# A change to a kernel

A Trainium2 kernel in raw Bass. Each change is traced through the code before it is run; then its result is given, and at the end why.

## The inputs

From the reference program:

~~~python
D_MODEL = 1024
BATCH = 1
SEQ = 1024
DEPTH = 2
N_ATTN_HEADS = 4
QK_NOPE_DIM = 128
QK_ROPE_DIM = 64
QK_HEAD_DIM = QK_NOPE_DIM + QK_ROPE_DIM
V_HEAD_DIM = 128
Q_RANK = 256
KV_RANK = 128
ATTN_WIDTH = N_ATTN_HEADS * V_HEAD_DIM
ROPE_THETA = 10000.0
Q_BLOCK = 128
CONV_CH = 512
CONV_WIDTH = 31
CONV_PAD = CONV_WIDTH // 2
D_MIX = ATTN_WIDTH + CONV_CH
IN_WIDTH = Q_RANK + KV_RANK + QK_ROPE_DIM + 2 * CONV_CH
N_EXPERTS = 16
CAPACITY_FACTOR = 2
EXPERT_FF = 1024
N_MOD = 6
EPS = 1e-6
DEPTH_2 = 1
HG_HEADS = 4
HG_KDIM = 128
HG_VDIM = 128
HG_WIDTH = HG_HEADS * HG_KDIM
CHUNK = 32
LRU_WIDTH = 512
LRU_BLOCKS = 8
LRU_BLOCK_DIM = LRU_WIDTH // LRU_BLOCKS
CONV_WIDTH_2 = 4
LRU_C = 8.0
D_MIX_2 = HG_WIDTH + LRU_WIDTH
D_IN = 4 * HG_WIDTH + 2 * LRU_WIDTH
D_FF = -(-8 * D_MODEL // (3 * 256)) * 256
_drawn_inputs = setup_inputs
def setup_inputs(seed=0):
    out = dict(first_inputs(seed))
    for name, value in second_inputs(seed + 1).items():
        if name != "x":
            out[name + "_2"] = value
    return out
def setup_inputs(seed=0):
    import zlib
    import numpy as np
    out = dict(_drawn_inputs(seed))
    spreads = {}
    factors = {'norm1_g': 4.03,
     'b_ada': 3.274,
     'q_latent_g': 8.0,
     'kv_latent_g': 4.405,
     'q_head_g': 8.0,
     'k_head_g': 8.0,
     'conv_b': 6.992,
     'conv_norm_g': 3.014,
     'conv_norm_b': 8.0,
     'norm2_g': 2.926,
     'mix_norm_w_2': 3.621,
     'hg_norm_w_2': 24.519,
     'lru_ba_2': 47.559,
     'lru_bx_2': 29.464,
     'ffn_norm_w_2': 13.245,
     'final_norm_w_2': 7.475,
     'conv_b_2': 4.688}
    for name, (base, spread) in spreads.items():
        noise = np.random.default_rng([zlib.crc32(name.encode()), seed]).standard_normal(out[name].shape)
        drawn = base * np.exp(spread * noise) if base else spread * noise
        out[name] = __import__('jax').numpy.asarray(drawn.astype(out[name].dtype))
    for name, factor in factors.items():
        out[name] = (out[name] * factor).astype(out[name].dtype)
    return out
~~~

## The kernel

This version passes the check below. Parts that the changes do not touch are left out, as marked.

~~~python
from contextlib import ExitStack, contextmanager
import numpy as np
import concourse.bass as bass
from concourse import mybir
F32 = mybir.dt.float32
F32R = mybir.dt.float32r
I32 = mybir.dt.int32
U32 = mybir.dt.uint32
ALU = mybir.AluOpType
ACT = mybir.ActivationFunctionType
AX = mybir.AxisListType
P = 128
S = 1024
# ... lines 14 to 44 left out
PARTS = 4
# ... lines 46 to 50 left out
LO_BUFS = 3
# ... lines 52 to 54 left out
CPB = P // CHUNK
# ... lines 56 to 61 left out
PRODUCTS = (("a11", 0), ("s1", 2), ("s2", 1), ("a12", 0), ("s3", 1), ("a22", 3), ("s4", 2))
# ... lines 63 to 97 left out
    def wait(self, n=None):
# ... lines 99 to 102 left out
def build(nc, A):
    sem_names = {}
    with ExitStack() as top:
# ... lines 106 to 120 left out
                    def _(pool):
                        own = sorted(sem_names[name].num for name in sem_names if name not in before)
                        for name in ("ex_gathered", "ex_scattered"):
                            if name in sem_names and name not in before:
                                pool.dma_reset(range(sem_names[name].num, sem_names[name].num + 1))
                        first = 0
                        for at in range(1, len(own) + 1):
                            if at == len(own) or own[at] != own[at - 1] + 1:
                                pool.sem_clear(range(own[first], own[at - 1] + 1))
                                first = at
# ... lines 131 to 195 left out
                    def _(sp):
                        def load(at):
                            c, n = order[at]
                            rows = A["w_ada"][c * DT + 2 * n:c * DT + 2 * n + 2]
                            sp.dma_start(ada_w[at][:], rows.rearrange("k p m -> p k m")).then_inc(ada_in[at], 16)
                        sp.dma_start(pos_i[:], A["positions"].to_broadcast((P, S))).then_inc(small_in, 16)
                        sp.dma_start(const[:], A["consts"][:, 0:CC["flip"][0]]).then_inc(small_in, 16)
                        sp.dma_start(c_col[:], A["c_cols"]).then_inc(small_in, 16)
                        sp.dma_start(x[:], A["x_t"].rearrange("(k p) s -> p k s", p=P)).then_inc(x_in, 16)
                        for at in range(ADA_RING):
                            load(at)
                        sp.dma_start(flip[:], A["consts"][:, CC["flip"][0]:N_CONST]).then_inc(more_in, 16)
                        sp.dma_start(b_ada[:].rearrange("p l n j -> p (l n j)"), A["b_ada_cols"]).then_inc(more_in, 16)
                        sp.dma_start(scols[:], A["second_cols"]).then_inc(more_in, 16)
                        sp.dma_start(lcols[:], A["layer_cols"][0]).then_inc(next_in, 16)
                        load_first(sp, A["w_in"], 0).then_inc(next_in, 16)
                        sp.wait_ge(next_in, 32)
                    @block.gpsimd
                    def _(pool):
                        pool.memset(mod_rows[:], 0.0).then_inc(zeroed, 1)
                        pool.memset(zero_row[:], 0.0).then_inc(zeroed, 1)
# ... lines 217 to 238 left out
                    def _(act):
                        act.wait_ge(small_in, 48)
                        act.activation(c_act[:], c_col[:], ACT.Silu).then_inc(c_ready, 1)
                        act.wait_ge(c_ready, 1)
                        act.wait_ge(x_in, 16)
                        for k in range(DT):
                            act.activation(x_sq[k][:], x[:, k, :], ACT.Square).then_inc(sq_done, 1)
                        act.wait_ge(tables_red, 2)
                        act.activation(sin[:], red[:, 0, :], ACT.Sin).then_inc(tables, 1)
                        act.activation(cos[:], red[:, 1, :], ACT.Sin).then_inc(tables, 1)
                        act.wait_ge(summed, 1)
                        act.activation(root[:], psum[:, 0, 0:TB], ACT.Sqrt, bias=EPS, scale=1.0 / D).then_inc(rooted, 1)
                        act.wait_ge(spread_done, 1)
                        act.copy(sq_sum[:], banks(2)).then_inc(copied, 1)
                        act.wait_ge(zeroed, 1)
                        for c in (1, 0):
                            act.wait_ge(multiplied, 2 - c)
                            act.copy(mod_rows[64 * c:64 * c + 1, :], mod_row(c, 0)).then_inc(rows_taken, 1)
# ... lines 257 to 378 left out
        def products(pe, out, w_hi, w_lo, x_hi, x_lo, first, last):
            for n, (wt, xt) in enumerate(((w_hi, x_hi), (w_hi, x_lo), (w_lo, x_hi))):
# ... lines 381 to 384 left out
        def half_products(pe, out, half, terms):
            for k, (w_hi, w_lo, x_hi, x_lo) in enumerate(terms):
                for n, (wt, xt) in enumerate(((w_hi, x_hi), (w_hi, x_lo), (w_lo, x_hi))):
# ... lines 388 to 470 left out
        def project(l, lcols, modl, gain, lc, shift, lat, y, mix, q):
            with ExitStack() as ctx:
# ... lines 473 to 486 left out
                with nc.Block() as block:
                    @block.sync
                    def _(sp):
                        tiles = tile_of(A["w_in"])
                        stream_tiles(sp, lambda n: tiles(n + l * IN_TILES), w, IN_TILES // 2)
                        for b in range(2):
                            sp.wait_ge(w["split"][b], 2 * pairs + 1)
                        for name, at in (("w_uq", q["w_uq"]), ("w_uk", q["w_k"])):
                            sp.dma_start(at, A[name][bass.ds(l, 1)].rearrange("a p n -> p (a n)")).then_inc(next_in, 16)
                        sp.wait_ge(next_in, 32)
                    @block.gpsimd
                    def _(pool):
                        pool.memset(y[:, :, 0:PAD], 0.0).then_inc(padded, 1)
                        pool.memset(y[:, :, PAD + S:YW], 0.0).then_inc(padded, 1)
                        split_lo_tiles(pool, w, IN_TILES // 2)
# ... lines 502 to 608 left out
                    def _(pe):
# ... lines 610 to 616 left out
                        def sums(i, rows):
# ... lines 618 to 627 left out
                        sums(0, (sq[:, 0, :],))
# ... lines 629 to 633 left out
                        sums(1, (sq[:, 1, :], sq[:, 0, :]))
# ... lines 635 to 674 left out
                    def _(sp):
                        sp.dma_start(w_v, A["w_uv"][bass.ds(l, 1)].rearrange("a p n -> p (a n)")).then_inc(w_in, 16)
                        with sp.Fori(0, TB) as i:
                            sp.dma_start(moe_rows[bass.ds(i * P, P), :], zero_row[:]).then_inc(zeroed, 16)
                        for pair in range(HEADS // 2):
                            sp.wait_ge(roped, pair + 2)
                            load_rope(sp, q, pair, slice(0, P), rope_loaded)
                        for pair in range(HEADS // 2):
                            sp.wait_ge(rope_loaded[pair], 64)
                        sp.wait_ge(zeroed, 16 * TB)
                    @block.gpsimd
                    def _(pool):
                        for pair in range(HEADS // 2):
                            two = slice(2 * pair, 2 * pair + 2)
                            pool.wait_ge(raw_done, n_k + 2 + 2 * pair + 2)
                            pool.tensor_copy(q["qs_hi"][:, two, :], q_nope[:, two, 0:P]).then_inc(staged[pair], 1)
                            pool.wait_ge(rope_loaded[pair], 64)
                            pool.tensor_copy(q["qs_rope_hi"][:, two, :], q["qs_rope"][:, two, :]).then_inc(staged[pair], 1)
                            pool.wait_ge(staged[pair], 2)
                            pool.tensor_tensor(q["qs_lo"][:, two, :], q_nope[:, two, 0:P], q["qs_hi"][:, two, :].bitcast(F32),
                                               ALU.subtract).then_inc(staged[pair], 1)
                            pool.tensor_tensor(q["qs_rope_lo"][:, two, :], q["qs_rope"][:, two, :], q["qs_rope_hi"][:, two, :].bitcast(F32),
                                               ALU.subtract).then_inc(staged[pair], 1)
# ... lines 698 to 937 left out
                    def _(sp):
                        sp.dma_start(first_out_tile(), tile_of(A["w_out"])(l * DT)).then_inc(next_in, 16)
                        with sp.Fori(0, last_blk) as blk:
                            nxt = blk + 1
                            for pair in range(HEADS // 2):
                                sp.wait_ge(staged[pair], 4 * blk + 4)
                                load_rope(sp, q, pair, bass.ds(nxt * P, P), rope_loaded)
                        for pair in range(HEADS // 2):
                            sp.wait_ge(rope_loaded[pair], 64 * last_blk)
                        sp.wait_ge(next_in, 16)
# ... lines 948 to 1116 left out
        def conv_norm_and_mix(l, lc, mix, gate, modl):
            with ExitStack() as ctx:
# ... lines 1119 to 1123 left out
                w_hi, w_lo = ([sb(f"lo_{n}{b}", [P, DT, P], F32R, ctx) for b in range(LO_BUFS)] for n in ("hi", "lo"))
                mix_hi, mix_lo = (sb(f"lo_mix_{n}", [P, DT, S], F32R, ctx) for n in ("hi", "lo"))
                names = ("sq", "added", "scaled", "silu", "hi", "lo", "sq_done",
                         "sq_added", "w_hi", "w_lo", "w_used", "x_added")
# ... lines 1128 to 1130 left out
                def raw_of(n):
                    return raw[n % LO_BUFS] if n else first_out_tile()
# ... lines 1133 to 1146 left out
                with nc.Block() as block:
                    @block.sync
                    def _(sp):
                        def load_tile(n):
                            if n > LO_BUFS:
                                sp.wait_ge(lo_split, n - LO_BUFS + 1)
                            sp.dma_start(raw_of(n), tiles(n + l * DT)).then_inc(w_in[n % LO_BUFS], 16)
# ... lines 1154 to 1174 left out
                    def _(pe):
# ... lines 1176 to 1178 left out
                        def take(n, k):
                            b = n % LO_BUFS
                            return products(pe, tile_banks[b], w_hi[b][:, k, :], w_lo[b][:, k, :], mix_hi[:, k, :], mix_lo[:, k, :],
# ... lines 1182 to 1210 left out
                        for half in range(2):
                            half_products(pe, tile_banks[b] + half, half, [(w_hi[b][:, k, :], w_lo[b][:, k, :], mix_hi[:, k, :], mix_lo[:, k, :])
# ... lines 1213 to 1216 left out
                    def _(dve):
# ... lines 1218 to 1221 left out
                        def split_low(n):
                            b = n % LO_BUFS
                            dve.wait_ge(hi_split, n + 1)
                            dve.tensor_tensor(w_lo[b][:], raw_of(n), w_hi[b][:].bitcast(F32), ALU.subtract).then_inc(lo_split, 1)
# ... lines 1226 to 1292 left out
                    def _(act):
                        def split_high(n):
# ... lines 1295 to 1299 left out
                            act.copy(w_hi[b][:], raw_of(n)).then_inc(hi_split, 1)
# ... lines 1301 to 1345 left out
                    def _(sp):
                        def x_back_in():
                            sp.wait_ge(lo_done, DT // 2)
                            back(sp, 0, DT // 2).then_inc(x_back, 16)
                        back(sp, DT // 2, DT).then_inc(x_back, 16)
                        stream_tiles(sp, tiles, w, DT // 2, x_back_in)
                        for b in range(2):
                            sp.wait_ge(w["split"][b], 2 * (DT // 2) + 1)
                            sp.dma_start(w["raw"][b][:], tile_of(A["w_gate_up"])(b)).then_inc(next_in[b], 16)
                        for b in range(2):
                            sp.wait_ge(next_in[b], 16)
                    @block.gpsimd
                    def _(pool):
                        pool.wait_ge(next_in[0], 16)
                        pool.wait_ge(w["done"][0], DT // 2 + 1)
                        pool.tensor_scalar(w["hi"][0][:], w["raw"][0][:], 1.0, None, ALU.mult).then_inc(next_hi, 1)
                        pool.wait_ge(next_hi, 1)
                        pool.tensor_tensor(w["lo"][0][:], w["raw"][0][:], w["hi"][0][:].bitcast(F32), ALU.subtract).then_inc(next_lo, 1)
# ... lines 1364 to 1389 left out
                    def _(pe):
                        linear(pe, lambda k: mix_hi[:, k, :], lambda k: mix_lo[:, k, :], DT, w, DT // 2, lo_done)
# ... lines 1392 to 1417 left out
        def experts_part(l, lc, modl, gain, shift, gate):
            with ExitStack() as ctx:
# ... lines 1420 to 1422 left out
                with ExitStack() as running:
# ... lines 1424 to 1427 left out
                    w_hi, w_lo = sem("ex_w_hi"), sem("ex_w_lo")
                    pieces = (expert_pieces(l), raw, hi, lo, loaded, w_hi, w_lo)
                    route(l, lc, modl, gain, shift, slots, slot_gate, token, pieces)
                    run_experts(l, slots, slot_gate, token, gate, pieces)
        def load_ahead(sp, e, j, pieces):
            load_piece, raw, _, _, loaded, _, w_lo = pieces
            split = sp.snap(sp.to_reg(PIECES * e + j + 1))
            sp.wait_ge(w_lo, 1)
            sp.wait_ge(w_lo, split)
            ahead = j + RAW
            load_piece(sp, raw[j % RAW], e + ahead // PIECES, ahead % PIECES).then_inc(loaded[j % RAW], 16)
        def route(l, lc, modl, gain, shift, slots, slot_gate, token, pieces):
            load_piece, raw, hi, lo, loaded, w_hi, w_lo = pieces
# ... lines 1441 to 1626 left out
        def run_experts(l, slots, slot_gate, token, gate, pieces):
            _, raw, hi, lo, loaded, w_hi, w_lo = pieces
            with ExitStack() as ctx:
# ... lines 1630 to 1651 left out
                sums = [raw[i][:].rearrange("p (t a) m -> p t (a m)", t=2) for i in range(PARTS)]
# ... lines 1653 to 1663 left out
                with nc.Block() as block:
                    @block.sync
                    def _(sp):
                        sp.wait_ge(gathered, 16)
                        sp.dma_start(lcols[:], A["layer_cols"][bass.ds((l + 1) % DEPTH, 1)].rearrange("a p n -> p (a n)")).then_inc(next_in, 16)
                        for j in range(PIECES):
                            load_ahead(sp, 0, j, pieces)
                        sp.dma_start(token_row[:], A["token_row"].to_broadcast((P, S))).then_inc(row_in, 16)
                        with sp.Fori(1, last) as e:
                            for j in range(PIECES):
                                load_ahead(sp, e, j, pieces)
                        for j in range(PIECES - RAW):
                            load_ahead(sp, last, j, pieces)
                        sp.wait_ge(scattered, 16 * last)
                        for i in range(PARTS):
                            sp.wait_ge(w_lo, PIECES * last + PIECES - RAW + i + 1)
                            sp.dma_start(sums[i], moe_rows[2 * i * P:2 * (i + 1) * P, :].rearrange("(t p) m -> p t m", p=P)).then_inc(
                                sums_in[i], 16)
                        sp.wait_ge(w_lo, PIECES * EXPERTS)
                        load_first(sp, A["w_in"], (l + 1) * IN_TILES).then_inc(next_in, 16)
                        sp.wait_ge(next_in, 32)
# ... lines 1685 to 1713 left out
                    def _(pe):
# ... lines 1715 to 1725 left out
                        def take(e, j, steps):
                            pe.wait_ge(w_lo, PIECES * e + j + 1)
# ... lines 1728 to 1755 left out
                        def sum_rows(n):
                            if n >= len(sum_banks):
                                pe.wait_ge(x_added, n - len(sum_banks) + 1)
                            for t in range(TB):
                                if n == 0 and t % 2 == 0:
                                    pe.wait_ge(sums_in[t // 2], 16)
                                pe.matmul(banks(sum_banks[n % 3])[:, t * P:(t + 1) * P], sums[t // 2][:, t % 2, n * P:(n + 1) * P], ident,
# ... lines 1763 to 1858 left out
                    def _(dve):
                        def split_lo(e, j):
                            dve.wait_ge(w_hi, PIECES * e + j + 1)
                            dve.tensor_tensor(lo[j % PARTS][:], raw[j % RAW][:], hi[j % PARTS][:].bitcast(F32), ALU.subtract).then_inc(w_lo, 1)
# ... lines 1863 to 1922 left out
        def second(out):
            def s2(name):
                return scols[:, SC[name][0]:SC[name][1]]
            with ExitStack() as outer:
                parts = {n: [sb(f"w2_{n}{b}", [P, DT, P], F32R, outer) for b in range(2)] for n in ("hi", "lo")}
                with ExitStack() as ctx:
                    mix = sb("mix2", [P, DT, S], F32, ctx)
                    lru = x[:, 0:LT, :]
                    with ExitStack() as before:
# ... lines 1932 to 1934 left out
                        project2(mix, qfg, xc, lru, v, kd, last, parts, s2)
                        mixers(qfg, v, kd, last, parts, s2)
                    x_saved, gained = [sem(f"ff_x_saved{i}") for i in range(2)], sem("ff_gained")
                    mix_out("so", tile_of(A["w_out_2"]), lambda k: lru[:, k, :] if k < LT else mix[:, k, :], parts,
                            lambda sp, a, b: sp.dma_start(x[:, a:b, :], x_rows[a * P:b * P, :].rearrange("(k p) s -> p k s", p=P)),
                            s2("ffn_norm"), x_saved, gained)
                feed_forward(s2("ffn_norm"), parts, x_saved, gained)
            final_norm(out, s2("final"))
# ... lines 1943 to 1954 left out
        def project2(mix, qfg, xc, lru, v, kd, last, parts, s2):
            q, f, g = (qfg[:, i, :, :] for i in range(3))
            with ExitStack() as ctx:
                xn_hi, xn_lo = (sb("xn_" + n, [P, DT, S], F32R, ctx) for n in ("hi", "lo"))
                w = split_tensors("p2", DT, ctx, parts)
                scale, gain = sq_sum, s2("mix_norm")
# ... lines 1961 to 1981 left out
                with nc.Block() as block:
                    @block.sync
                    def _(sp):
                        tiles = tile_of(A["w_in"])
                        stream_tiles(sp, lambda n: tiles(n + DEPTH * IN_TILES), w, n_pairs, lambda: sp.dma_start(
                            x_rows.rearrange("(k p) s -> p k s", p=P), x[:]).then_inc(x_out, 16))
                        sp.wait_ge(x_out, 16)
                    @block.gpsimd
                    def _(pool):
                        pool.memset(reset, 1.0).then_inc(reset_done, 1)
                        pool.wait_ge(reset_done, 1)
                        pool.memset(reset.rearrange("p (c t) -> p c t", t=CHUNK)[:, :, 0:1], 0.0).then_inc(reset_done, 1)
                        split_tiles(pool, w, n_pairs)
                    @block.tensor
                    def _(pe):
                        def gate_products(j):
                            pe.wait_ge(conv, LTAPS * (j + 1))
                            if j == 0:
                                pe.wait_ge(w_in, 64)
                            for n, wt in enumerate((w_a, w_x)):
                                if j > 0:
                                    pe.wait_ge(gates, 2 * j - 1 + n)
                                for half in range(2):
                                    mm = pe.matmul(bank(gate_banks[n] + half), wt[:, j, :], xc[:, j, half_of(half)], start=True, stop=True)
                                mm.then_inc(prod, 1)
                        linear(pe, lambda k: xn_hi[:, k, :], lambda k: xn_lo[:, k, :], DT, w, n_pairs, lo_done,
                               after=[(x_pair + 1 + j, lambda j=j: gate_products(j)) for j in range(LT)])
                    @block.scalar
                    def _(act):
# ... lines 2011 to 2022 left out
                        def recurrence(j):
# ... lines 2024 to 2027 left out
                            act.activation(r, banks(gate_banks[0]), ACT.Sigmoid, bias=s2("ba")[:, one]).then_inc(gates, 1)
                            act.wait_ge(prod, 2 * j + 2)
                            act.activation(ig, banks(gate_banks[1]), ACT.Sigmoid, bias=s2("bx")[:, one]).then_inc(gates, 1)
# ... lines 2031 to 2068 left out
                    def _(dve):
# ... lines 2070 to 2075 left out
                        dve.tensor_tensor(lb[:, 0, :], s2("lb0"), s2("lb1"), ALU.subtract).then_inc(lbs, 1)
# ... lines 2077 to 2080 left out
                        la = s2("lru_a")
# ... lines 2082 to 2095 left out
                        def sums(h):
# ... lines 2097 to 2117 left out
                        def convolve(j):
                            cw, cb = s2("conv_w"), s2("conv_b")
# ... lines 2120 to 2165 left out
                        sums(0)
                        sums(1)
# ... lines 2168 to 2172 left out
                        sums(2)
                        evict(HG + 3)
                        sums(3)
# ... lines 2176 to 2199 left out
        def mixers(qfg, v, kd, last, parts, s2):
            q, ks, g = (qfg[:, i, :, :] for i in range(3))
            out = kd
            with ExitStack() as ctx:
# ... lines 2204 to 2212 left out
                names = ("ones", "init", "factors", "first_staged", "staged", "scores", "masked", "ke_turned", "v_turned", "ke_copied",
                         "v_copied", "update", "state", "outs", "squared", "sums", "logged", "inverted", "gated", "normed", "next_in", "next_hi", "next_lo")
                (ones_done, init, factors, first_staged, staged, scores, masked, ke_turned, v_turned, ke_copied, v_copied, update,
                 state_done, outs, squared, sums, logged, inverted, gated, normed, next_in, next_hi,
# ... lines 2217 to 2249 left out
                with nc.Block() as block:
                    @block.sync
                    def _(sp):
                        load_first(sp, A["w_out_2"], 0).then_inc(next_in, 16)
                        sp.wait_ge(next_in, 16)
                    @block.gpsimd
                    def _(pool):
                        pool.memset(factor[:], 1.0).then_inc(ones_done, 1)
                        for h in range(HG):
                            pool.tensor_copy(causal[:, h, :], cc("causal")).then_inc(init, 1)
                        pool.memset(sc_t[:], 0.0).then_inc(init, 1)
                        pool.wait_ge(factors, 9)
                        for t in range(1, TB):
                            if t >= 2:
                                pool.wait_ge(ke_turned, t - 1)
                                pool.wait_ge(scores, t - 1)
                                pool.wait_ge(outs, t - 1)
                            stage(pool, t, staged)
                    @block.tensor
                    def _(pe):
# ... lines 2270 to 2310 left out
                        def row_of_sums(t):
# ... lines 2312 to 2314 left out
                            pe.matmul(bank(sum_bank), ones, sq[:, t % 2, :], start=True, stop=True).then_inc(sums, 1)
# ... lines 2316 to 2345 left out
                    def _(act):
# ... lines 2347 to 2354 left out
                        def square(t):
                            act.wait_ge(outs, t + 1)
                            if t >= 2:
                                act.wait_ge(sums, t - 1)
                            act.activation(sq[:, t % 2, :], bank(out_banks[t % 2]), ACT.Square).then_inc(squared, 1)
                        def invert(t):
                            row = rstd[:, t % 2, :, :].rearrange("p h m -> p (h m)")
                            act.wait_ge(sums, t + 1)
# ... lines 2363 to 2380 left out
                    def _(dve):
# ... lines 2382 to 2399 left out
                        def gate(t):
                            dve.wait_ge(squared, t + 1)
                            dve.scalar_tensor_tensor(out=out[:, :, block_of(t)], in0=heads_of(out_banks[t % 2]), scalar=s2("hg_norm"),
# ... lines 2403 to 2411 left out
                        s0, s1, s2_, s3 = (from_start[:, :, :, c] for c in range(CPB))
# ... lines 2413 to 2419 left out
                        fs.inc(dve.tensor_copy(s1, l0))
                        fs.inc(dve.tensor_tensor(s2_, l0, l1, ALU.mult))
                        fs.wait()
                        fs.inc(dve.tensor_tensor(s3, s2_, l2, ALU.mult))
                        fs.wait()
                        fs.inc(dve.tensor_tensor(block_last[:], s3, l3, ALU.mult))
# ... lines 2426 to 2448 left out
        def feed_forward(gain, parts, x_saved, gained):
            kts = [DT // 2] * FFT + [kt for kt in DOWN_CHUNKS for _ in range(DT // 2)]
            n_units, n_products = len(kts), len(PRODUCTS)
# ... lines 2452 to 2455 left out
            lo_of = {"s1": 1, "s2": 2, "a1": 3, "a22": 4, "s34": 5}
            first_lo_of = {"a1": 1, "s1": 2, "s2": 3, "a22": 4, "s34": 5}
            sum_of = {"s1": 1, "s2": 2, "s4": 3, "s3": 4}
            t_of = {"t1": 1, "t2": 2, "t3": 3, "t4": 4}
            n_pairs = FFT // 2
            with ExitStack() as ctx:
                blocks = sb("ff_blocks", [P, n_products, 2, DT // 2, HALF], F32R, ctx)
                more = {n: sb(f"ff_a_{n}", [P, 3 * DT // 2, P], F32R, ctx) for n in ("hi", "lo")}
                s12 = sb("ff_s12", [P, 2, HALF], F32, ctx)
# ... lines 2465 to 2475 left out
                names = ("last_sq", "x_hi", "x_lo", "t_made", "prod", "p1", "ev", "dn", "sums", "w_hi", "w_lo", "silu1", "silu2",
                         "t_sum", "b_hi", "b_lo", "sq_done", "sq_added")
                (last_sq, x_hi, x_lo, t_made, prod, p1_done, ev_done, dn_done, sums, w_hi, w_lo, silu1, silu2, t_sum, b_hi, b_lo,
                 sq_done, sq_added) = [sem("ff_" + n) for n in names]
                raw_in = [sem(f"ff_raw_in{b}") for b in range(2)]
# ... lines 2481 to 2485 left out
                def a_part(part, name, kt):
                    if name in ("a1", "a11", "a12"):
                        at = {"a1": slice(0, 2 * kt), "a11": slice(0, kt), "a12": slice(kt, 2 * kt)}[name]
                        return parts[part][0][:, at, :]
                    if name in ("s1", "a22"):
                        at = 0 if name == "s1" else DT // 2
                        return parts[part][1][:, at:at + kt, :]
                    at = {"s2": slice(0, kt), "s34": slice(DT // 2, DT // 2 + 2 * kt), "s4": slice(DT // 2, DT // 2 + kt),
                          "s3": slice(DT // 2 + kt, DT // 2 + 2 * kt)}[name]
# ... lines 2495 to 2497 left out
                def raw_block(n, first, count=1):
                    width = kts[n] * P
                    return raw[n % 2][:, first * width:(first + count) * width]
                def raw_of(n, name):
                    if name in ("s1", "s2"):
                        return s12[:, 0 if name == "s1" else 1, 0:kts[n] * P]
                    return {"a1": raw_block(n, 0, 2), "s34": raw_block(n, 1, 2), "a22": raw_block(n, 3)}[name]
# ... lines 2505 to 2519 left out
                def lo_at(n, name):
                    return len(lo_of) * n + (lo_of if n else first_lo_of)[name]
                def sum_at(n, name):
                    return len(sum_of) * n + sum_of[name]
# ... lines 2524 to 2529 left out
                with nc.Block() as block:
                    @block.sync
                    def _(sp):
                        def load_raw(n):
                            if n >= 2:
                                sp.wait_ge(w_lo, lo_at(n - 2, "s34"))
                            if n < FFT:
                                sp.dma_start(raw[n % 2].rearrange("p (b n) -> p b n", b=2), A["w_gate_up"][2 * n:2 * n + 2].rearrange(
                                    "b p n -> p b n")).then_inc(raw_in[n % 2], 16)
                            else:
                                sp.dma_start(raw_block(n, 0, 4), A["w_down_2"][n - FFT, :, 0:4 * kts[n] * P]).then_inc(raw_in[n % 2], 16)
# ... lines 2541 to 2565 left out
                        load_x(0)
                        late = period_blocks(n)
                        stored(n_products * DOWN_CHUNKS[0] - 1)
                        load_slot(0, n, 0)
                        load_raw(n + 2)
                        load_slot(1, n, 1)
                        store_block(late[0])
                        store_block(late[1])
                        load_slot(2, n, 2)
                        load_slot(3, n, 2)
                        store_block(late[2])
                        load_slot(4, n, 3)
                        store_block(late[3])
                        load_slot(5, n, 4)
                        load_slot(6, n, 5)
                        n = FFT
                        load_raw(n + 2)
                        for g in period_blocks(n):
                            store_block(g)
                        load_x(1)
                        stored(n_products * sum(DOWN_CHUNKS[:2]) - 1)
                        load_slot(7, FFT - 1, 5)
                        load_slot(8, FFT - 1, 6)
                        stored(n_products * n_pairs - 1)
                        load_x(2)
                        load_x(3)
                        for n in range(FFT + 1, n_units):
                            if n + 2 < n_units:
                                load_raw(n + 2)
                            chunk, o = divmod(n - FFT, DT // 2)
                            if o == DT // 2 - 1:
                                for i in range(n_products):
# ... lines 2598 to 2603 stand in the diff
                            kt, name, out = kts[n], PRODUCTS[i][0], bank(4 * (n % 2) + PRODUCTS[i][1])
                            high, low = a_part("hi", name, kt), a_part("lo", name, kt)
                            fresh = i in (0, 1, 2, 5)
                            for k in range(kt):
                                if ready is not None:
                                    ready(k)
                                for j, (wt, xt) in enumerate(((high, block_hi), (high, block_lo), (low, block_hi))):
                                    mm = pe.matmul(out, wt[:, k, :], xt(k), start=fresh and k == 0 and j == 0, stop=k == kt - 1 and j == 2,
                                                   skip_group_check=True)
                            mm.then_inc(prod, 1)
                        def unit(n):
                            def x_ready(i):
                                def ready(k):
                                    if k % 2 == 0:
                                        pe.wait_ge(x_lo, 2 * i + k // 2 + 1)
                                return ready
                            for i in range(n_products):
                                if i == 0 and n >= FFT + 2:
                                    pe.wait_ge(dn_done, dn_at(n - 2, "x12"))
                                elif i == 0 and n >= 2:
                                    pe.wait_ge(ev_done, ev_at(n - 2, "g2"))
                                if i == 0 and n == 1:
                                    pe.wait_ge(before["logged"], 2)
                                if i == 0 and n > 0:
                                    pe.wait_ge(w_lo, lo_at(n, "a1"))
                                if i in (1, 2) and n == 0:
                                    pe.wait_ge(w_lo, lo_at(0, "s1" if i == 1 else "s2"))
                                if i == 4:
                                    pe.wait_ge(w_lo, lo_at(n, "s34"))
                                if i == 3:
                                    pe.wait_ge(p1_done, n + 1)
                                if n < FFT:
# ... lines 2636 to 2654 left out
                        for n in range(n_units):
# ... lines 2656 to 2665 left out
                    def _(act):
                        def part_hi(n, name):
                            act.copy(flat_part("hi", name, kts[n]), raw_of(n, name)).then_inc(w_hi, 1)
                        def s34_hi(n):
                            act.wait_ge(sums, sum_at(n, "s3"))
# ... lines 2671 to 2673 left out
                        def s1_hi(n):
                            act.wait_ge(sums, sum_at(n, "s1"))
                            if n:
                                act.wait_ge(prod, prod_at(n - 1, 1))
                            part_hi(n, "s1")
                        def s2_hi(n):
                            act.wait_ge(sums, sum_at(n, "s2"))
                            if n:
                                act.wait_ge(prod, prod_at(n - 1, 2))
                            part_hi(n, "s2")
                        def a1_hi(n):
                            act.wait_ge(raw_in[n % 2], 16 * ((n + 1) // 2 if n % 2 else n // 2))
                            act.wait_ge(prod, prod_at(n - 1, 3))
                            part_hi(n, "a1")
                        def a22_hi(n):
                            if n:
                                act.wait_ge(raw_in[n % 2], 16 * ((n + 1) // 2 if n % 2 else n // 2))
# ... lines 2691 to 2758 left out
                        for n in range(1, n_units):
# ... lines 2760 to 2776 left out
                            if n + 1 < n_units:
# ... lines 2778 to 2781 left out
                            if n + 1 < n_units:
                                s2_hi(n + 1)
                            if n == FFT:
                                for g in todo:
                                    block_hi(g)
                            if n + 1 < n_units:
                                a1_hi(n + 1)
                            if n < FFT:
                                gate_1(n)
                            if n + 1 < n_units:
                                a22_hi(n + 1)
                            o = n - (n_units - DT // 2)
                            if n == n_units - DT // 2:
                                act.preload_act_table_set(LOG_EXP)
                            if 1 <= o:
                                act.wait_ge(dn_done, dn_at(n - 1, "x12"))
                                for tile in (2 * o - 2, 2 * o - 1):
                                    if tile >= 2:
                                        act.wait_ge(sq_added, max(1, tile - 2))
                                    square(tile, (slice(0, S),), 1)
                        n = n_units - 1
                        act.wait_ge(sq_added, DT - 3)
                        act.wait_ge(dn_done, dn_at(n, "x21"))
                        square(DT - 1, (slice(0, S),), 1)
                        square(DT - 2, (first_half,), 1)
                        act.wait_ge(dn_done, dn_at(n, "x12"))
                        square(DT - 2, (second_half,), 1)
                        inverse_norms(act, r, sum_bank, sq_sum)
                    @block.vector
                    def _(dve):
                        def part_lo(n, name):
# ... lines 2813 to 2831 stand in the diff
                            if n <= FFT and n:
                                dve.wait_ge(ev_done, ev_at(n - 1, "hid"))
                            elif n:
                                dve.wait_ge(dn_done, dn_at(n - 1, "u12"))
                            dve.tensor_tensor(u2, bank(4 * (n % 2) + 1), p1, ALU.add).then_inc(ev_done if n < FFT else dn_done, 1)
                        def take_u3(n):
                            dve.wait_ge(prod, prod_at(n, 4))
                            if n <= FFT and n:
                                dve.wait_ge(ev_done, ev_at(n - 1, "c21"))
                            elif n:
                                dve.wait_ge(dn_done, dn_at(n - 1, "x2"))
                            dve.tensor_tensor(u3, bank(4 * (n % 2) + 1), p1, ALU.add).then_inc(ev_done if n < FFT else dn_done, 1)
                        def gate_in(n):
                            dve.wait_ge(prod, prod_at(n, 3))
                            if n == 0:
                                dve.wait_ge(before["inverted"], 2)
                            else:
                                dve.wait_ge(ev_done, ev_at(n - 1, "hid"))
                            dve.tensor_tensor(sil1, bank(4 * (n % 2)), scale[:, first_half], ALU.mult).then_inc(ev_done, 1)
                        def up_second(n):
                            if n >= 2:
                                dve.wait_ge(b_lo, n_products * (n // 2 - 1) + (7 if n % 2 else 5))
                            if n == 0:
                                dve.wait_ge(x_lo, 2 * n_products)
                            dve.wait_ge(ev_done, ev_at(n, "u3"))
                            dve.tensor_tensor(hid[n % 2][:, second_half], bank(4 * (n % 2) + 2), u3, ALU.add).then_inc(ev_done, 1)
                        def up_first(n):
                            dve.wait_ge(prod, prod_at(n, 5))
                            dve.tensor_tensor(hid[n % 2][:, first_half], u3, bank(4 * (n % 2) + 3), ALU.subtract).then_inc(ev_done, 1)
                            dve.wait_ge(ev_done, ev_at(n, "c21"))
                            dve.tensor_tensor(hid[n % 2], hid[n % 2], scale[:], ALU.mult).then_inc(ev_done, 1)
                        def gate_in_2(n):
# ... lines 2864 to 2921 left out
                            dve.tensor_tensor(near, bank(4 * (n % 2) + 2), near, ALU.add).then_inc(dn_done, 1)
                        def add_square(tile):
                            dve.wait_ge(sq_done, tile + 1)
                            if tile > 1:
                                dve.wait_ge(sq_added, tile - 1)
                            dve.tensor_tensor(sq_sum[:], square_of(0) if tile == 1 else sq_sum[:], square_of(tile), ALU.add).then_inc(sq_added, 1)
                        def x_t1(h):
                            near = slice(2 * h, 2 * h + 2)
                            dve.tensor_tensor(x[:, near, second_half], x[:, near, second_half], x[:, near, first_half],
                                              ALU.subtract).then_inc(t_made, 1)
                        def x_t2(h):
                            near, far = slice(2 * h, 2 * h + 2), slice(DT // 2 + 2 * h, DT // 2 + 2 * h + 2)
                            dve.wait_ge(x_lo, 2 + h + 1)
                            dve.wait_ge(gained, DT // 2 + 2 * h + 2)
                            dve.tensor_tensor(x[:, near, second_half], x[:, far, second_half], x[:, near, second_half],
                                              ALU.subtract).then_inc(t_made, 1)
                        def x_t3(h):
                            near = slice(2 * h, 2 * h + 2)
                            dve.wait_ge(t_made, 2 + h + 1)
                            dve.wait_ge(x_lo, h + 1)
                            dve.tensor_tensor(x[:, near, first_half], x[:, near, second_half], x[:, near, first_half],
                                              ALU.subtract).then_inc(t_made, 1)
                        def x_t4(h):
                            near, far = slice(2 * h, 2 * h + 2), slice(DT // 2 + 2 * h, DT // 2 + 2 * h + 2)
                            dve.wait_ge(x_lo, 6 + h + 1)
                            dve.tensor_tensor(x[:, far, first_half], x[:, near, second_half], x[:, far, first_half],
                                              ALU.subtract).then_inc(t_made, 1)
                        def x_block_lo(i, h):
                            dve.wait_ge(x_hi, 2 * i + h + 1)
                            dve.tensor_tensor(x_part(i, 1, h), x_source(i, h), x_part(i, 0, h).bitcast(F32), ALU.subtract).then_inc(x_lo, 1)
                        dve.sem_inc(w_lo, 1)
                        x_t1(0)
# ... lines 2954 to 2960 stand in the diff
                        part_lo(0, "s1")
                        part_lo(0, "s2")
                        x_t2(1)
                        x_block_lo(2, 0)
                        x_block_lo(2, 1)
                        x_block_lo(3, 0)
                        x_t3(0)
                        x_block_lo(3, 1)
# ... lines 2969 to 2975 stand in the diff
                        part_lo(0, "a22")
# ... lines 2977 to 2983 stand in the diff
                        part_lo(1, "s2")
                        gate_in(0)
# ... lines 2986 to 2992 stand in the diff
                            more_units = n + 1 < n_units
                            q = (n - 1) // 2
                            if n <= FFT:
                                gate_in_2(n - 1)
                            else:
# ... lines 2998 to 3005 stand in the diff
                            if n < FFT and n % 2:
                                if q:
                                    block_lo(n_products * (q - 1) + 5)
                                    block_lo(n_products * (q - 1) + 6)
                                t_1(q)
                            elif n <= FFT:
                                t_2_and_3(q)
                            if more_units:
                                part_lo(n + 1, "s1")
                            if n >= FFT:
                                take_c5(n)
                            if n < FFT and n % 2:
                                block_lo(n_products * q)
                            elif n <= FFT:
                                block_lo(n_products * q + 2)
                                block_lo(n_products * q + 3)
                            take_u2(n)
                            if more_units:
                                part_lo(n + 1, "s2")
                            if n < FFT:
                                block_lo(n_products * q + (1 if n % 2 else 4))
                                gate_in(n)
                            else:
                                if n == FFT:
                                    t_4(q)
                                    for i in range(4, n_products):
                                        block_lo(n_products * q + i)
                                add_x11(n)
                            if more_units:
                                part_lo(n + 1, "a1")
                            take_u3(n)
                            if n < FFT:
# ... lines 3038 to 3045 stand in the diff
                                add_x21(n)
                            if more_units:
                                part_lo(n + 1, "a22")
                            o = n - (n_units - DT // 2)
                            if o >= 1:
                                for tile in (2 * o - 2, 2 * o - 1):
                                    if tile:
                                        add_square(tile)
                        add_x12(n_units - 1)
        def final_norm(out, gain):
            with ExitStack() as ctx:
                res = sb("res", [P, DT, S], F32, ctx)
                scaled, stored = sem("fn_scaled"), sem("fn_stored")
                with nc.Block() as block:
                    @block.vector
                    def _(dve):
                        scale_rows(dve, res, gain, scaled)
                    @block.sync
                    def _(sp):
                        for k in range(DT):
                            sp.wait_ge(scaled, k + 1)
                            sp.dma_start(out[k * P:(k + 1) * P, :], res[:, k, :]).then_inc(stored, 16)
                        sp.wait_ge(stored, 16 * DT)
        with own_semaphores():
            setup()
        with nc.Fori(0, DEPTH) as l:
            layer(l)
        first_only.close()
        second(A["out"])
    return sem_names
def host_arrays(inputs):
# ... lines 3077 to 3176 left out
~~~

## The check

Each version is built for the chip and then run in the instruction-level simulator with its race detector on. The run must end, and the outputs must be finite and agree with the reference within bounds. A version can fail by a data race, a semaphore race, a deadlock, NaN or inf, wrong values, a read of memory that it has not written, or a refusal by the build. The simulator fills memory that was never written with NaN and refuses most reads of bytes that still belong to an earlier tile. The race detector takes semaphore waits and drains, with what follows from them, as order. Queue order serves between TensorE's matmuls and transposes, except in the row-tile case below; on another engine it does not order a compute instruction's write after an earlier compute instruction's read, whatever the distance. It also counts as data races, when nothing orders them, two engines on one PSUM bank and 32-partition quadrant, reads included; two matmuls from different row tiles of one tiling mode into one bank and quadrant; and two Pool instructions in which different Q7 cores both read or both write the same 16 partitions, the cores being counted from each operand's start partition. A wait on an engine's compute instruction covers its earlier compute instructions. Most reads of SBUF or PSUM bytes last written under another tensor's name are refused, padding included.

## Change 1, to the kernel above

~~~diff
--- before.py
+++ after.py
@@ -2598,6 +2598,24 @@
                                     m = n_products * chunk + i + SLOTS
                                     if m < n_products * len(DOWN_CHUNKS):
                                         load_slot(m, n, i)
+                    @block.gpsimd
+                    def _(pool):
+                        def first_sums(n):
+                            if n:
+                                pool.wait_ge(raw_in[n % 2], 16 * ((n + 1) // 2 if n % 2 else n // 2))
+                                pool.wait_ge(w_lo, lo_at(n - 1, "s2"))
+                                pool.wait_ge(sums, sum_at(n - 1, "s3"))
+                            pool.tensor_tensor(raw_of(n, "s1"), raw_block(n, 2), raw_block(n, 3), ALU.add).then_inc(sums, 1)
+                            pool.wait_ge(sums, sum_at(n, "s1"))
+                            pool.tensor_tensor(raw_of(n, "s2"), raw_of(n, "s1"), raw_block(n, 0), ALU.subtract).then_inc(sums, 1)
+                        def second_sums(n):
+                            if n:
+                                pool.wait_ge(w_lo, lo_at(n, "a1"))
+                            pool.tensor_tensor(raw_block(n, 1), raw_block(n, 1), raw_of(n, "s2"), ALU.subtract).then_inc(sums, 1)
+                            pool.tensor_tensor(raw_block(n, 2), raw_block(n, 0), raw_block(n, 2), ALU.subtract).then_inc(sums, 1)
+                        for n in range(n_units):
+                            first_sums(n)
+                            second_sums(n)
                     @block.tensor
                     def _(pe):
                         def product(n, i, block_hi, block_lo, ready=None):
@@ -2813,19 +2831,6 @@
                             dve.wait_ge(w_hi, lo_at(n, name))
                             dve.tensor_tensor(flat_part("lo", name, kts[n]), raw_of(n, name), flat_part("hi", name, kts[n]).bitcast(F32),
                                               ALU.subtract).then_inc(w_lo, 1)
-                        def first_sums(n):
-                            if n:
-                                dve.wait_ge(raw_in[n % 2], 16 * ((n + 1) // 2 if n % 2 else n // 2))
-                                dve.wait_ge(w_lo, lo_at(n - 1, "s2"))
-                                dve.wait_ge(sums, sum_at(n - 1, "s3"))
-                            dve.tensor_tensor(raw_of(n, "s1"), raw_block(n, 2), raw_block(n, 3), ALU.add).then_inc(sums, 1)
-                            dve.wait_ge(sums, sum_at(n, "s1"))
-                            dve.tensor_tensor(raw_of(n, "s2"), raw_of(n, "s1"), raw_block(n, 0), ALU.subtract).then_inc(sums, 1)
-                        def second_sums(n):
-                            if n:
-                                dve.wait_ge(w_lo, lo_at(n, "a1"))
-                            dve.tensor_tensor(raw_block(n, 1), raw_block(n, 1), raw_of(n, "s2"), ALU.subtract).then_inc(sums, 1)
-                            dve.tensor_tensor(raw_block(n, 2), raw_block(n, 0), raw_block(n, 2), ALU.subtract).then_inc(sums, 1)
                         def take_u2(n):
                             dve.wait_ge(p1_done, n + 1)
                             dve.wait_ge(prod, prod_at(n, 2))
@@ -2954,7 +2959,6 @@
                         x_block_lo(0, 0)
                         x_t1(1)
                         x_block_lo(0, 1)
-                        first_sums(0)
                         x_block_lo(1, 0)
                         x_t2(0)
                         x_block_lo(1, 1)
@@ -2969,7 +2973,6 @@
                         x_t3(1)
                         take_u2(0)
                         x_block_lo(4, 0)
-                        second_sums(0)
                         x_t4(0)
                         x_block_lo(4, 1)
                         x_t4(1)
@@ -2977,7 +2980,6 @@
                         part_lo(0, "s34")
                         x_block_lo(5, 0)
                         x_block_lo(5, 1)
-                        first_sums(1)
                         x_block_lo(6, 0)
                         x_block_lo(6, 1)
                         part_lo(1, "s1")
@@ -2986,7 +2988,6 @@
                         part_lo(1, "a1")
                         take_u3(0)
                         up_second(0)
-                        second_sums(1)
                         up_first(0)
                         part_lo(1, "a22")
                         for n in range(1, n_units):
@@ -2998,8 +2999,6 @@
                                 add_x12(n - 1)
                             if 2 < n < FFT and n % 2:
                                 t_4(q - 1)
-                            if more_units:
-                                first_sums(n + 1)
                             if n <= FFT:
                                 hidden(n - 1)
                             part_lo(n, "s34")
@@ -3038,8 +3037,6 @@
                                 up_second(n)
                             else:
                                 add_x2(n)
-                            if more_units:
-                                second_sums(n + 1)
                             if n < FFT:
                                 up_first(n)
                             else:
~~~

### Trace

1. The hunks, in order.
- 2598: adds a `@block.gpsimd` program to the feed-forward block. `first_sums(n)` writes `s12` halves s1 and s2; `second_sums(n)` rewrites `raw_block(n, 1)` and `raw_block(n, 2)`. It waits on `raw_in`, `w_lo` and `sums`, and increments `sums`. It runs for n = 0 .. n_units-1.
- 2813: removes both functions from the vector program.
- 2954, 2969, 2977, 2986: remove vector calls `first_sums(0)`, `second_sums(0)`, `first_sums(1)`, `second_sums(1)`.
- 2998, 3038: remove the loop calls for n + 1.
No PSUM bank, shape or allocation changes.

2. Are the operands legal on Pool? `s12` is an SBUF tensor, F32, and `raw_of` takes every other part from the raw blocks. The raw tiles are SBUF tiles, and the kernel already feeds `w["raw"][0]` to `pool.tensor_tensor` in F32 in the preceding block. Add and subtract are already used on that engine. Nothing is in PSUM, which the Trainium skill's PSUM page forbids to GpSimd. Legal.

3. Who fills raw[0] before `first_sums(0)`, which has no `raw_in` wait? `a1_hi` would wait for 16*(0//2) = 0 at n = 0, and `a22_hi` waits only `if n:`. The preceding block loads `A["w_gate_up"](b)` tiles into `w["raw"][b]` and SP waits `next_in[b], 16` there. The binding of `raw` to those tensors is in left-out lines, but the removed vector version had the same first reads at an early point with no wait, so moving them to another engine after a block start does not change who wrote them.

4. The values. `sum_of` is s1 1, s2 2, s4 3, s3 4. The Pool program increments in order s1, s2, block 1 (s4), block 2 (s3). Unit 0 gives 1, 2, 3, 4; unit 1 gives 5 to 8; the last gives 4*n_units. Every increment of `sums` in the printed code is now on Pool alone, so no two engines mix on it. The arithmetic is unchanged.

5. Could Pool overwrite s12 too early? At n = 1 it waits `raw_in[1]` >= 16, `w_lo` >= `lo_at(0, "s2")` = 3 and `sums` >= 4. `w_lo` is 1 from `dve.sem_inc(w_lo, 1)`, 2 after `part_lo(0, "s1")`, 3 after `part_lo(0, "s2")`. Each `part_lo` first waits `w_hi`, so the ScalarE read in `part_hi` is done too. At n = 5: `w_lo` >= 5*4 + 2 = 22, `sums` >= 20, raw_in[1] >= 48; the last trip has the same form. The second half of s12, read by Pool in the s4 subtraction, is closed by `sums` >= `sum_at(n - 1, "s3")`.

6. Could SP reload a raw tile while Pool uses it? `load_raw(n)` waits `w_lo` >= `lo_at(n - 2, "s34")`. That lo follows `w_hi` for s34, and `s34_hi` begins with `act.wait_ge(sums, sum_at(n, "s3"))`. So Pool's four instructions of unit n-2 precede the reload. Covered.

7. Could Pool overwrite blocks 1 and 2 before others read them? For n >= 1, `pool.wait_ge(w_lo, lo_at(n, "a1"))` = 5n+3 covers the a1 split, which reads blocks 0 and 1. Block 2 is read by the s1 addition on Pool, and the `sums` >= `sum_at(n, "s1")` wait follows it. For n = 0 the a1 part belongs to the earlier block, as the initial `sem_inc` shows.

8. Now the same-engine read-after-write on s2. Who orders `raw_of(n, "s2")` as written in `first_sums` before `raw_block(n, 1) - raw_of(n, "s2")` in `second_sums`? For n = 1: the wait for `lo_at(1, "a1")` = 8 stands between them. On the vector queue `part_lo(1, "s2")` precedes `part_lo(1, "a1")`; it waits for the s2 high copy, which waits for `sums` >= `sum_at(1, "s2")` = 6. So s2 has completed. For n = 5 the wait is 28, with the same chain; the last unit too.

9. For n = 0 the Pool stream is:
- s1 add, `sums` becomes 1;
- `pool.wait_ge(sums, 1)`;
- `pool.tensor_tensor(raw_of(0, "s2"), raw_of(0, "s1"), raw_block(0, 0), ALU.subtract)`, `sums` becomes 2;
- `if n:` is false, so no wait;
- `pool.tensor_tensor(raw_block(0, 1), raw_block(0, 1), raw_of(0, "s2"), ALU.subtract)`.
The last reads all the bytes that its immediate predecessor writes, and no `sums` >= 2 wait stands between. In the old vector stream, `part_lo(0, "s1")` and `part_lo(0, "s2")` lay between `first_sums(0)` and `second_sums(0)`; the latter's `dve.wait_ge(w_hi, lo_at(0, "s2"))` came through ScalarE's `act.wait_ge(sums, sum_at(0, "s2"))`. The move loses that order.

10. Does Pool queue order close it? The Trainium skill's GPSIMD page says that completion gates whatever waits on the semaphore and does not hold back the next Pool instruction. Here each core reads its own 16 partitions, so its stale case (another core's partitions) is not the one at hand. The check, however, counts waits and drains as order, and gives queue order only to TensorE. The preceding pair, s1 then s2, has its explicit wait for the same kind of dependency. So the s2 pair at unit 0 is unordered on every schedule.

11. Deadlock? Pool at n needs the a1 low of n, which needs ScalarE's `a1_hi(n)`, `raw_in` and `prod_at(n - 1, 3)`; unit n-1's i = 3 product waits `p1_done`, and none of these wait for `second_sums(n)`. `first_sums(n + 1)` needs a load gated by unit n-1's s34. No printed cycle.

12. Vector waits that vanished: `raw_in`, `w_lo` for s2 and a1, `sums`. `part_lo` gets raw data through `w_hi`, whose ScalarE producers wait `raw_in` and `sums`. The printed `take_u2`, `take_u3`, `gate_in`, `up_second` and `up_first` name their own `ev_done`, `b_lo` or `prod` waits. `hidden`, `t_1` and the `add_x` bodies are partly left out and are not judged.

13. Weighing. Values, legality, reload order and progress hold on the printed lines. The one certain fault is at the first unit: s12's s2 half is written and then read by consecutive Pool instructions with no semaphore between. The forecast is a data race in SBUF, met at n = 0 of the new Pool program.

Verdict before the run: it fails with a data race (chance of passing: 6 in 100).

### Result

The version failed with a data race.

~~~text
RaceCondition: Single-core race (core 0)
READ(ff_s12) without proper synchronization with prior op WRITE(ff_s12) which is Pool instruction #401, but this READ is only synchronized with Pool instructions through #400.
Prior Instruction I-8427 :  PL TensorTensor wait:S[ff_sums]>=1 out=[dt.float32@ff_s12_set+512:[[1024, 128], [1, 512]]] in=[dt.float32@ff_s12_set:[[1024, 128], [1, 512]], dt.float32@first_w_set:[[2048, 128], [1, 512]]] op=AluOpType.subtract  update:S[ff_sums]++1
Current Instruction I-8428 :  PL TensorTensor out=[dt.float32@first_w_set+512:[[2048, 128], [1, 512]]] in=[dt.float32@first_w_set+512:[[2048, 128], [1, 512]], dt.float32@ff_s12_set+512:[[1024, 128], [1, 512]]] op=AluOpType.subtract  update:S[ff_sums]++1
~~~

## Trying a fix

Step 9 found this fault. Pool instruction #401, I-8427, is unit 0's s2 subtraction; I-8428 reads `ff_s12_set+512` while synchronized only through #400, the s1 add. The repair supplies the missing `sums` >= 2 wait, placed in `second_sums` before its first read.

~~~diff
--- before.py
+++ after.py
@@ -2612,4 +2612,5 @@
                             if n:
                                 pool.wait_ge(w_lo, lo_at(n, "a1"))
+                            pool.wait_ge(sums, sum_at(n, "s2"))
                             pool.tensor_tensor(raw_block(n, 1), raw_block(n, 1), raw_of(n, "s2"), ALU.subtract).then_inc(sums, 1)
                             pool.tensor_tensor(raw_block(n, 2), raw_block(n, 0), raw_block(n, 2), ALU.subtract).then_inc(sums, 1)
~~~

The wait asks for 4n + 2, which the s2 subtraction just ahead of it supplies, so it cannot block for good. At unit 0 it orders the write of s2 before the read; at later units it only repeats the `w_lo` chain. The remaining risk is a left-out vector body that leaned on the waits moved to Pool; the printed bodies name their own waits, so a pass is likely. Chance of passing: 84 in 100.

The patched version passed the check.

The pass confirms that this wait closes the reported race; the patched version was not run on a chip. It cures the fault by making the read follow the s2 write, and the change stays whole. At unit 0 the Pool queue now waits there. From unit 1 on, the `lo_at(n, "a1")` wait already carries that order, so the line adds none. The end of `first_sums` could hold the wait too.

## Why change 1 failed

The rule is the check's own: waits and drains give order, and queue order serves only TensorE here. Before the change, `part_lo(0, "s2")` stood between the two vector instructions, and its `w_hi` wait reached back to the s2 write through ScalarE. Harm on a chip is unclear: each core reads what it wrote itself, and the Trainium skill's GPSIMD page names stale reads for partitions that a different core wrote.

The trace in hindsight. Step 9 decided it, and step 10 gave the right rule; both hold.

Step 2 is not supported by the printed lines for the addition: "Add and subtract are already used on that engine". Every printed `pool.tensor_tensor` of the kernel before the change uses `ALU.subtract`; no printed one uses `ALU.add`, though the patched version passed with it.

Step 3 rested on left-out lines for what fills `raw`; the message shows that the first unit reads `first_w_set`. Steps 11 and 12 also leaned on left-out bodies. The pass of the patched version shows no deadlock, and no race from the vector waits that vanished, in the simulator.

To carry over. When work moves from one engine's queue to another's, take each pair of accesses to the same bytes of which at least one is a write, and list the instructions that used to stand between the two and what they waited on. Check the first trip apart wherever a wait sits under `if n:`.
